# A change to a kernel

A Trainium2 kernel in raw Bass for eight cores. Each change is traced through the code before it is run; then its result is given, and at the end why.

## The inputs

From the reference program:

~~~python
D_MODEL = 1024
BATCH = 1
SEQ = 1024
DEPTH = 1
HG_HEADS = 4
HG_DK = 128
HG_DV = 128
HG_W = HG_HEADS * HG_DK
HG_VW = HG_HEADS * HG_DV
HG_CHUNK = 64
SB_HEADS = 8
SB_DH = 64
SB_W = SB_HEADS * SB_DH
DA_HEADS = 4
DA_DH = 64
DA_DV = 2 * DA_DH
DA_QK = DA_HEADS * 2 * DA_DH
DA_W = DA_HEADS * DA_DV
REL_BUCKETS = 32
REL_MAX_DIST = 128
D_FF = 2816
CONV_W = 3
Q_BLOCK = 128
N_BRANCH = 3
RMS_EPS = 1e-6
IN_SPLITS = (HG_W, HG_W, HG_VW, HG_VW,
             SB_W, SB_W, SB_W,
             DA_QK, DA_QK, DA_W,
             N_BRANCH * D_MODEL)
IN_WIDTH = sum(IN_SPLITS)
kernel_name = 'hybrid_hgrn2_stickbreak_diffattn_block'
_drawn_inputs = setup_inputs
def setup_inputs(seed: int = 0) -> dict:
    key = jax.random.key(seed)
    ks = jax.random.split(key, 18)
    def nrm(k, shape, scale):
        return jax.random.normal(k, shape, jnp.float32) * scale
    ff2 = 2 * D_FF
    return {
        'x': nrm(ks[0], (BATCH, SEQ, D_MODEL), 1.0),
        'attn_norm_w': 1.0 + nrm(ks[1], (DEPTH, D_MODEL), 0.05),
        'w_in': nrm(ks[2], (DEPTH, D_MODEL, IN_WIDTH), D_MODEL ** -0.5),
        'hgrn_lower_bounds': nrm(ks[3], (DEPTH, HG_W), 0.5),
        'hgrn_onorm_w': 1.0 + nrm(ks[4], (DEPTH, HG_DV), 0.05),
        'w_hgrn_out': nrm(ks[5], (DEPTH, HG_VW, D_MODEL), HG_VW ** -0.5),
        'w_sb_out': nrm(ks[6], (DEPTH, SB_W, D_MODEL), SB_W ** -0.5),
        'diff_lambda': nrm(ks[7], (DEPTH, 4, DA_DH), 0.1),
        'diff_onorm_w': 1.0 + nrm(ks[8], (DEPTH, DA_DV), 0.05),
        'w_diff_out': nrm(ks[9], (DEPTH, DA_W, D_MODEL), DA_W ** -0.5),
        'rel_bias': nrm(ks[10], (REL_BUCKETS, DA_HEADS), 0.5),
        'w_out': nrm(ks[11], (DEPTH, D_MODEL, D_MODEL), D_MODEL ** -0.5),
        'ffn_norm_w': 1.0 + nrm(ks[12], (DEPTH, D_MODEL), 0.05),
        'w_up': nrm(ks[13], (DEPTH, D_MODEL, ff2), D_MODEL ** -0.5),
        'conv_w': nrm(ks[14], (DEPTH, CONV_W, ff2), CONV_W ** -0.5),
        'conv_b': nrm(ks[15], (DEPTH, ff2), 0.01),
        'w_down': nrm(ks[16], (DEPTH, D_FF, D_MODEL), D_FF ** -0.5),
        'final_norm_w': 1.0 + nrm(ks[17], (D_MODEL,), 0.05),
    }
def setup_inputs(seed=0):
    import zlib
    import numpy as np
    out = dict(_drawn_inputs(seed))
    spreads = {}
    factors = {'hgrn_onorm_w': 3.697, 'conv_b': 8.0, 'diff_onorm_w': 3.813, 'ffn_norm_w': 3.15}
    for name, (base, spread) in spreads.items():
        noise = np.random.default_rng([zlib.crc32(name.encode()), seed]).standard_normal(out[name].shape)
        drawn = base * np.exp(spread * noise) if base else spread * noise
        out[name] = __import__('jax').numpy.asarray(drawn.astype(out[name].dtype))
    for name, factor in factors.items():
        out[name] = (out[name] * factor).astype(out[name].dtype)
    return out
~~~

## The kernel

This version passes the check below. Parts that the changes do not touch are left out, as marked.

~~~python
from contextlib import ExitStack
import math
import numpy as np
import concourse.bass as bass
from concourse import mybir
F32 = mybir.dt.float32
F32R = mybir.dt.float32r
I32 = mybir.dt.int32
ALU = mybir.AluOpType
ACT = mybir.ActivationFunctionType
AX = mybir.AxisListType
CORES = 8
P = 128
S = 1024
D = 1024
KT = D // P
HALF = 512
NT = S // P
HALO = 2
NQ = P + HALO
OWN = slice(HALO, NQ)
HEADS = 4
DH = 64
# ... lines 24 to 26 left out
FT = 2816 // P
DOWN_LAG = 3
EPS = 1e-6
# ... lines 30 to 32 left out
QK_SCALE = DH ** -0.5
# ... lines 34 to 36 left out
EXP_LN = "natural_log_exp_and_others"
CHUNK = P
CHUNKS = S // CHUNK
# ... lines 40 to 48 stand in the diff
ROW = ASC + DESC
HG, SB, DA = range(3)
LEFT, RIGHT, BOTH = range(3)
W_IN = {"hq": 0, "hf": 4, "hv": 8, "hg": 12, "sq": 16, "sk": 20, "sv": 24, "dq": 28, "dk": 32, "dv": 36, "gate": 40}
SLOTS, LATE_SLOTS = 4, 3
RAW_SLOTS, W_RAW, K_RAW, V_RAW, A_RAW = 9, 8, 8, 1, 4
BANKS = 4
# ... lines 56 to 64 left out
def make_units():
# ... lines 66 to 73 left out
    for kind, args in mlp_sequence():
        units.append(("up", args[0] + FT * args[1]) if kind == "up" else ("down", args[0]))
    return units
UNITS = make_units()
AT = {u: n for n, u in enumerate(UNITS)}
def own_after(q):
# ... lines 80 to 92 stand in the diff
def value_cols(half):
    return slice(0, 4 * P) if half == BOTH else slice(2 * P * half, 2 * P * (half + 1))
def make_groups():
    groups = []
    add = lambda kind, args, unit, parts=KT: groups.append((kind, args, AT[unit], parts))
    values = lambda b, w: [add("V", (b, half, i), ("in", W_IN[w] + 2 * (half == RIGHT))) for half, i in value_order(b)]
# ... lines 99 to 105 stand in the diff
        for h in range(2):
            add("F", (u, h), col("hf", u))
    values(SB, "sv")
    for u in range(4):
        if u == 0:
            add("Q", (SB, u), col("sq", u))
        add("K", (SB, u, 0), col("sk", u))
# ... lines 113 to 132 left out
GROUPS = make_groups()
GROUP_AT = {(kind, args): g for g, (kind, args, _, _) in enumerate(GROUPS)}
def last_unit(g, part):
# ... lines 136 to 142 stand in the diff
        return 1 if args[-1] == 1 and part == parts - 1 else 0
    if kind == "y":
        return 1 if args[1] % 2 == 1 and part == parts - 1 else 0
    return 1 if part == parts - 1 else 0
def used_events():
    at = {AT["down", f]: ("down_ps", f + 1) for f in range(FT)}
    for g, (_, _, unit, parts) in enumerate(GROUPS):
        for i in range(last_unit(g, parts - 1)):
# ... lines 151 to 154 left out
def is_split(n):
    kind, *args = UNITS[n]
    parts = ("hv", "hf", "sv", "sk", "dv", "dk")
# ... lines 158 to 160 left out
LATE = SPLIT_OF[AT["down", 0]]
def before(i):
    size, first = (SLOTS, 0) if i < LATE else (LATE_SLOTS, LATE)
# ... lines 164 to 173 left out
def make_order():
    order = []
    state = {"split": 0, "used": 0, "part": 0, "hi": 0}
    waiting, consumed = [], set()
    def parts_of(*names, together=1):
        out = []
        for first in range(0, len(names), together):
            block = names[first:first + together]
            counts = [1 if name[0] == "down" else GROUPS[GROUP_AT[name]][3] for name in block]
            for part, name in [(part, name) for part in range(counts[0]) for name in block]:
                down, parts = name[0] == "down", counts[0]
                g = None if down else GROUP_AT[name]
                steps = [("down",) + name[1] if down else ("mm", g, part)]
                state["part"] += KT if down else 1
                unit, count = (AT["down", name[1][0]], 1) if down else (GROUPS[g][2], last_unit(g, part))
# ... lines 189 to 191 left out
                at = state["split"]
                if state["part"] - state["hi"] >= HI_GAP and at < len(SPLITS):
                    if state["used"] > (AT["branch", DA, KT // 2 - 1] if before(at) is None else before(at)):
                        steps.append(("hi", at))
                        waiting.append((state["part"] + (LO_LAG if at >= LATE else 0), at))
                        state["split"] += 1
                        state["hi"] = state["part"]
                while waiting and waiting[0][0] <= state["part"]:
                    steps.append(("lo", waiting.pop(0)[1]))
                if part == parts - 1 and not down:
                    steps.insert(1 if name[0] == "out" else len(steps), ("evac", g))
                out.append(steps)
        return out
    def run(parts, between=()):
        between = list(between)
        for n, steps in enumerate(parts):
            while between and between[0][0] <= n:
# ... lines 209 to 260 stand in the diff
    order.append(("hg_gate",))
    run(parts_of(("F", (0, 0)), ("F", (0, 1))))
    for u in range(1, HEADS):
        run(parts_of(("F", (u, 0)), ("F", (u, 1))),
# ... lines 265 to 316 left out
SIG_TILES = ((0, 2 * KT), (2 * KT, 3 * KT))
NZ, NE, NS, NW = 5, 2, 3, 3
C_SLOTS = 4
# ... lines 320 to 322 left out
def make_places():
    step_at = {}
    for at, step in enumerate(ORDER):
        step_at[step] = at
    group_end = {}
    for g, (_, _, unit, parts) in enumerate(GROUPS):
        for i in range(last_unit(g, parts - 1)):
# ... lines 330 to 336 stand in the diff
    for count, at in ((RAW_SLOTS, lambda i: 0),
                      (W_RAW, lambda i: group_end[SPLITS[LATE - SLOTS + i // 2]]),
                      (K_RAW, lambda i: step_at["da_logits", HEADS - 1, 1]),
                      (V_RAW, lambda i: step_at["da_pv", HEADS - 1]),
                      (A_RAW, lambda i: step_at["evac", GROUP_AT["y", (DA, KT - 1)]])):
        for i in range(count):
            free.append((at(i), slot))
            slot += 1
    places, issue, last = [], [], 0
# ... lines 346 to 352 stand in the diff
    return places, issue
PLACES, ISSUED_AT = make_places()
def product(eng, out, a_hi, a_lo, b_hi, b_lo, start, stop):
    eng.matmul(out, a_hi, b_hi, start=start, stop=False, skip_group_check=True)
    eng.matmul(out, a_hi, b_lo, start=False, stop=False, skip_group_check=True)
    return eng.matmul(out, a_lo, b_hi, start=False, stop=stop, skip_group_check=True)
def f32(ap):
    return ap.bitcast(F32)
def at_least(eng, sem, value):
    if value > 0:
        eng.wait_ge(sem, value)
class Sems(dict):
    def __init__(self, nc, names):
# ... lines 366 to 372 stand in the diff
qe_e qe_ok inter_ps intra_ps o_ok
fin_sq fin_ss fin_ln fin_r fin_rg fin_o
mask_ok z_ok zc_ok cap_ok e_ok l_ok sp_ok sp_hi sp_lo tri_ok rest_ok sarg_ok w_ok w_hi w_lo pv_ok so_hi
# ... lines 376 to 380 left out
def program(nc, dram, out):
    with ExitStack() as outer:
# ... lines 383 to 386 left out
        def sb(ctx, name, shape, dt=F32):
            return ctx.enter_context(nc.sbuf_tensor(name, shape, dt))
# ... lines 389 to 396 left out
        ones = sb(stay, "ones", [P, P])
        small = sb(stay, "small", [P, 64])
        normw = small[:, 0:2 * KT].rearrange("p (n k) -> p n k", n=2)
        eps, hg_onorm, da_onorm, neg_lam = (small[:, 2 * KT + i:2 * KT + 1 + i] for i in range(4))
        sel = small[:, 2 * KT + 4:2 * KT + 6]
        lam2 = small[:, 30:32]
# ... lines 403 to 409 stand in the diff
        tmp = sb(stay, "tmp", [P, 4, NQ])
        def filler(ctx, name, columns):
            sb(ctx, name, [P, columns])
        region_a, region_b = ExitStack(), ExitStack()
        hT = sb(region_a, "hT", [P, KT, 2, S], F32R)
        with ExitStack() as plain:
            v_plain = sb(plain, "v_plain", [P, NT, 2, 4 * P])
        v = sb(region_b, "v", [P, NT, 2, 4 * P], F32R)
# ... lines 418 to 424 stand in the diff
        with ExitStack() as hg:
            hge = sb(hg, "hg_e", [P, S])
            logf = sb(hg, "hg_logf", [P, S])
# ... lines 428 to 457 left out
        bias = sb(region_a, "da_bias", [P, 2, S])
# ... lines 459 to 497 left out
        bank = lambda b: ps[b // 2][:, (b % 2) * HALF:(b % 2 + 1) * HALF]
        T0, T1 = ps[2], ps[3]
        keys = lambda u: (k01, k23)[u // 2][:, u % 2]
# ... lines 501 to 507 stand in the diff
        xslot = lambda l: (hge[:, 0:HALF], hge[:, HALF:S], logf[:, 0:HALF])[l % 3]
        kq = logf[:, HALF:S]
        flat = lambda ap: ap.rearrange("p c t -> p (c t)")
        def ring(i, part):
            return W[:, i % SLOTS, part] if i < LATE else W_late[:, (i - LATE) % LATE_SLOTS, part]
        def raw_of(n):
            slot = PLACES[n]
            for tiles, count in ((raw, RAW_SLOTS), (raw_w, W_RAW), (raw_k, K_RAW), (raw_v, V_RAW), (raw_a, A_RAW)):
                if slot < count:
                    return tiles[:, slot]
                slot -= count
        def x_of(q):
            return xr[X_SLOT[q]][:]
        def x_loaded(eng, q):
            eng.wait_ge(x_in[X_SLOT[q]], 16 if q < X_SLOTS else 32)
# ... lines 523 to 527 left out
        def out_wait(eng, g):
            count = sum(is_plain(n) == is_plain(g) for n in range(g + 1))
            eng.wait_ge(s["values_out" if is_plain(g) else "evacuated"], count)
# ... lines 531 to 542 left out
        def fin_tiles(b):
            if b == HG:
                return hg_o, tmp[:, 0:HEADS], by_head(logf[:, 0:HEADS * NQ])
            return da_o[:], by_head(lg[:, 0, 0:HEADS * NQ]), by_head(lg[:, 1, 0:HEADS * NQ])
        @block.sync
        def _(sp):
# ... lines 549 to 556 stand in the diff
                earlier = [m for m in range(n) if PLACES[m] == slot]
                if earlier:
# ... lines 559 to 565 stand in the diff
                    used_wait(sp, SPLITS[LATE - SLOTS + (slot - RAW_SLOTS) // 2])
                elif slot >= RAW_SLOTS + W_RAW + K_RAW + V_RAW:
                    sp.wait_ge(s["m_sum"], 2 * KT)
                elif slot >= RAW_SLOTS + W_RAW + K_RAW:
                    sp.wait_ge(s["da_pv"], HEADS)
                elif slot >= RAW_SLOTS:
                    sp.wait_ge(s["lg_ps"], 1 + 2 * HEADS)
                if n >= IN_FLIGHT:
                    raw_loaded(sp, n - IN_FLIGHT)
                sp.dma_start(raw_of(n), dram["weights"][n]).then_inc(raw_in[n % IN_FLIGHT], 16)
            def load_bias(u):
                if u >= 2:
                    sp.wait_ge(s["lg_ok"], 1 + 4 * (u - 1))
                src = bias_rows[u, 2:2 + PAST]
                src = bass.AP(src.tensor, src.offset, [[1, P], [1, PAST]])
                sp.dma_start(bias[:, u % 2, P:S], src).then_inc(s[f"head_in{u % 2}"], 16)
# ... lines 582 to 590 stand in the diff
                             (ident[:], dram["ident"])):
                sp.dma_start(dst, src).then_inc(s["rows_in"], 16)
            loaded = SLOTS
            for at, step in enumerate(ORDER):
                kind = step[0]
                if kind == "norm" and step[1] in X_SLOT[X_SLOTS:]:
                    load_x(X_SLOT.index(step[1], X_SLOTS))
                elif kind == "rows":
                    sp.wait_ge(s["row_ok"], 3)
                    sp.dma_start(bias_rows, rowmask[:]).then_inc(s["rows_out"], 16)
                elif kind == "hg_gate":
                    sp.wait_ge(s["rows_out"], 16)
                    sp.wait_ge(s["hT_lo"], CHUNKS)
                    sp.dma_start(levels[:], dram["hg_levels"]).then_inc(s["levels_in"], 16)
                elif kind == "sb_setup":
                    sp.wait_ge(s["fin_o"], 1)
                    sp.dma_start(mask_raw[:], dram["sb_masks"]).then_inc(s["sb_const_in"], 16)
                elif kind == "da_load":
                    sp.wait_ge(s["done"], past_k)
# ... lines 610 to 710 left out
        def _(act):
            act.preload_act_table_set(EXP_LN)
            def split_hi(n):
                if hi_by(n) == "act":
                    make_hi(act, n)
                    act.activation(ring(n, 0), raw_of(SPLITS[n]), ACT.Copy).then_inc(s["hi_act"], 1)
            def evacuate(g):
                kind, args = GROUPS[g][:2]
                ps_g = bank(g % BANKS)
                if kind == "V":
                    b, half, i = args
                    act.wait_ge(s["done"], g + 1)
                    if b == SB and (half, i) in ((LEFT, 0), (BOTH, 2)):
                        act.wait_ge(s["state_ps"], 2 if half == LEFT else HEADS)
                    if b == DA and i == 0:
                        act.wait_ge(s["pv_ok"], 2 * NT if half == LEFT else HEADS * NT)
                    cols = value_cols(half)
# ... lines 728 to 736 stand in the diff
                        act.activation(v[:, i, 0, cols], ps_g, ACT.Copy).then_inc(s["v_hi"], 1)
                elif kind == "K":
                    b, u, h = args
                    act.wait_ge(s["done"], g + 1)
                    if b == SB:
                        act.wait_ge(s["fin_o"], 1)
                        at_least(act, s["z_ok"], NT * (u - 1))
# ... lines 744 to 747 left out
                    act.activation(slot[:, 0, cols], ps_g, ACT.Copy).then_inc(s["v_hi"], 1)
                elif kind == "F":
# ... lines 750 to 752 left out
                    act.wait_ge(s["done"], g + 1)
                    at_least(act, s["turned"], u)
                    act.activation(hge[:, cols], ps_g, ACT.Abs).then_inc(s["abs_ok"], 1)
                    act.wait_ge(s["abs_ok"], n + 1)
                    act.activation(hge[:, cols], hge[:, cols], ACT.Exp, scale=-1.0).then_inc(s["exp_ok"], 1)
# ... lines 758 to 766 left out
                elif kind == "Q" and args[0] == SB:
# ... lines 768 to 772 left out
                    for h in range(2):
                        rows, cols = slice(DH * h, DH * (h + 1)), slice(NQ * h, NQ * (h + 1))
                        act.activation(q_bd[rows, u % 2, 0, cols], ps_g[rows, 0:NQ], ACT.Copy,
                                       scale=QK_SCALE).then_inc(s["q_hi"], 1)
                elif kind == "Q" and args[0] == DA:
# ... lines 778 to 781 left out
                    for h in range(2):
                        rows = slice(DH * h, DH * (h + 1))
                        act.activation(hq[rows, u, 0, 8 * h + u:8 * h + u + 5:4], ps_g[rows, 0:HALO], ACT.Copy,
                                       scale=QK_SCALE).then_inc(s["q_hi"], 1)
# ... lines 786 to 791 left out
            def up(n):
                if n < 2 * FT:
# ... lines 794 to 798 left out
                    act.activation(c[:, f % C_SLOTS, i], bank(g % BANKS)[:, OWN], ACT.Identity, bias=taps[:, 3:4],
                                   scale=taps[:, 2:3]).then_inc(s["c0_ok"], 1)
# ... lines 801 to 808 left out
            def finish(b, part):
# ... lines 810 to 826 left out
                for i in range(2):
                    act.activation(r[:, 2 * i:2 * i + 2], bank(4 + i)[:, 0:2 * NQ].rearrange("p (h q) -> p h q", h=2), ACT.Ln,
                                   bias=eps, scale=1.0 / P).then_inc(s["fin_ln"], 1)
                act.wait_ge(s["fin_ln"], 2 * n)
                act.activation(r, r, ACT.Exp, scale=-0.5).then_inc(s["fin_r"], 1)
            def stick(k):
# ... lines 833 to 841 left out
                if k < K:
                    act.wait_ge(s["cap_ok"], k + 1)
                    act.activation(e[:, k % NE], e[:, k % NE], ACT.Exp).then_inc(s["e_ok"], 1)
                    act.wait_ge(s["e_ok"], k + 1)
                    act.activation(e[:, k % NE], e[:, k % NE], ACT.Ln, bias=1.0).then_inc(s["l_ok"], 1)
                i = k - PV
                if i >= 0 and i % NT == NT - 1:
                    u = i // NT
                    act.wait_ge(s["pv_ok"], i + 1)
                    for h in range(2):
                        rows, cols = slice(DH * h, DH * (h + 1)), slice(NQ * h, NQ * (h + 1))
                        act.activation(oT[SB][rows, u], bank(7)[rows, cols], ACT.Copy).then_inc(s["so_hi"], 1)
            for step in ORDER:
# ... lines 855 to 861 left out
                elif kind == "sq":
                    q = args[0]
                    x_loaded(act, q)
# ... lines 865 to 875 stand in the diff
                elif kind == "own":
                    act.wait_ge(s["y_ok"], normed(1))
                    for i in range(HALO):
                        act.activation(h_own[:, :, 1 - i:2 - i], xr[1][:, :, i:i + 1], ACT.Copy).then_inc(s["own_ok"], 1)
                elif kind == "rows":
                    act.wait_ge(s["lam_step"], 2)
                    act.activation(lam2, lam2, ACT.Exp).then_inc(s["lam_step"], 1)
                elif kind == "root":
# ... lines 884 to 894 stand in the diff
                    act.wait_ge(s["y_ok"], normed(q))
                    act.activation(hT[:, :, 0, CHUNK * q:CHUNK * (q + 1)], x_of(q), ACT.Copy).then_inc(s["hT_hi"], 1)
                elif kind == "hg_gate":
                    act.wait_ge(s["rows_out"], 16)
                    act.wait_ge(s["hT_lo"], CHUNKS)
                    out_wait(act, g_of("G", HG, 3))
# ... lines 901 to 951 left out
                elif kind == "sig":
                    first, end = SIG_TILES[args[0]]
# ... lines 954 to 980 left out
        def _(dve):
# ... lines 982 to 986 left out
            def evacuate(g):
                kind, args = GROUPS[g][:2]
                ps_g = bank(g % BANKS)
                if is_plain(g):
                    return
                if kind == "V" or kind == "K":
                    dve.wait_ge(s["v_hi"], HI_GROUPS.index(g) + 1)
                    if kind == "V":
                        b, half, i = args
# ... lines 996 to 1182 left out
            for step in ORDER:
# ... lines 1184 to 1194 left out
                    dve.tensor_tensor(squares[:, 0:4], squares[:, 0:4], squares[:, 4:8], ALU.add).then_inc(s["sq_half"], 1)
# ... lines 1196 to 1198 left out
                elif kind == "xw":
                    q = args[0]
                    x_q = x_of(q)
                    dve.wait_ge(s["sq_ok"], q + 1)
                    if q == 0:
                        dve.wait_ge(s["const_in"], 16)
                    dve.tensor_tensor(x_q, x_q, small[:, 0:KT].rearrange("p (k o) -> p k o", o=1).to_broadcast([P, KT, CHUNK]),
                                      ALU.mult).then_inc(s["xw_ok"], 1)
                elif kind == "rows":
# ... lines 1208 to 1217 left out
                    dve.wait_ge(s["lam_step"], 3)
                    dve.tensor_tensor(neg_lam, lam2[:, 1:2], lam2[:, 0:1], ALU.subtract).then_inc(s["lam_step"], 1)
                    dve.wait_ge(s["lam_step"], 4)
# ... lines 1221 to 1231 stand in the diff
                    q = args[0]
                    cols = slice(CHUNK * q, CHUNK * (q + 1))
                    dve.wait_ge(s["hT_hi"], normed(q))
                    dve.tensor_tensor(hT[:, :, 1, cols], x_of(q), f32(hT[:, :, 0, cols]),
                                      ALU.subtract).then_inc(s["hT_lo"], 1)
# ... lines 1237 to 1243 left out
                elif kind == "hg_diag":
                    dve.wait_ge(s["hg_x"], HEADS)
                    out_wait(dve, g_of("Q", HG, HEADS - 1))
# ... lines 1247 to 1305 left out
                elif kind == "norm3":
                    dve.wait_ge(s["final_in"], 16)
                    for half in range(2):
                        cols = slice(HALF * half, HALF * (half + 1))
                        dve.wait_ge(s["sq3_ok"], half + 1)
# ... lines 1311 to 1313 left out
                    dve.tensor_scalar(y3[:, 0:HALF], y3[:, 0:HALF], r3, None, ALU.mult).then_inc(s["y3_dve"], 1)
        @block.tensor
        def _(pe):
# ... lines 1317 to 1328 stand in the diff
                first, last = part == 0, part == parts - 1
                ps_g = bank(g % BANKS)
# ... lines 1331 to 1344 stand in the diff
                    if b == HG and first:
                        pe.wait_ge(s["hT_lo"], normed(i))
                    rows = slice(P * i, P * (i + 1))
                    slot = SPLIT_OF[n] % SLOTS
                    tiles = 4 if half == BOTH else 2
                    w_hi, w_lo = (W[:, slot:slot + tiles, w, part] for w in range(2))
                    mm = product(pe, ps_g[:, 0:tiles * P], hT[:, part, 0, rows], hT[:, part, 1, rows], w_hi, w_lo, first, last)
# ... lines 1352 to 1355 left out
                elif kind in ("Q", "G", "gate"):
                    if first:
                        pe.wait_ge(s["own_ok"], 3)
# ... lines 1359 to 1378 left out
            def down(f):
                n, last = AT["down", f], f == FT - 1
# ... lines 1381 to 1392 left out
            def stick(k):
# ... lines 1394 to 1428 left out
                if i >= 0:
                    u, j = divmod(i, NT)
                    pe.wait_ge(s["w_lo"], i + 1)
                    if j == 0:
                        at_least(pe, s["so_hi"], 2 * u)
                        out_wait(pe, g_of("V", SB, *((BOTH, NT - 1) if u < 2 else (RIGHT, 1))))
# ... lines 1435 to 1438 left out
            for step in ORDER:
                kind, args = step[0], step[1:]
                if kind == "mm":
                    part_of(*args)
# ... lines 1443 to 1459 stand in the diff
                elif kind == "rows":
                    pe.wait_ge(s["rows_in"], 64)
                    pe.wait_ge(s["ln_ok"], CHUNKS)
# ... lines 1463 to 1466 left out
                elif kind == "hg_turn":
                    u = args[0]
                    if u == 0:
                        pe.wait_ge(s["row_ok"], 3)
                        pe.wait_ge(s["ln_ok"], CHUNKS)
                    pe.wait_ge(s["tiny_ok"], 2 * u + 2)
                    at_least(pe, s["krow_ok"], u)
                    pe.matmul(bank(7)[0:1, 0:P], k128[:, u:u + 1], ident[:], start=True, stop=True,
                              skip_group_check=True).then_inc(s["krow_ps"], 1)
                    pe.wait_ge(s["hg_x"], u + 1)
                    at_least(pe, s["xT_ok"], u)
                    for i in range(1, NT):
                        mm = pe.transpose(T0[:, P * (i - 1):P * i], hge[:, P * i:P * (i + 1)], ident[:])
                    mm.then_inc(s["turned"], 1)
                elif kind == "hg_state":
# ... lines 1482 to 1488 stand in the diff
                        pe.matmul(bank(6)[:, 0:P], xT[:, i - 1], v_plain[:, i, 0, cols], start=i == 1, stop=i == NT - 1,
                                  skip_group_check=True)
                    pe.wait_ge(s["krow_ok"], u + 1)
                    pe.matmul(bank(6)[:, P:2 * P], krow[:], v_plain[0:1, 1, 0, cols], start=True, stop=True,
                              skip_group_check=True).then_inc(s["state_ps"], 1)
                elif kind == "hg_halo":
                    u = args[0]
                    pe.wait_ge(s["s128_ok"], u + 1)
                    if u == 0:
                        out_wait(pe, g_of("Q", HG, HEADS - 1))
                    at = 2 * P + 2 * u
                    pe.matmul(bank(7)[:, at:at + 1], S129[:], q_halo[:, u, 0:1], start=True, stop=True, skip_group_check=True)
                    pe.matmul(bank(7)[:, at + 1:at + 2], S128[:, u], q_halo[:, u, 1:2], start=True, stop=True,
                              skip_group_check=True).then_inc(s["halo_ps"], 1)
                elif kind == "hg_diag_mm":
                    pe.wait_ge(s["kq_ok"], 1)
                    pe.wait_ge(s["xT_ok"], HEADS)
                    pe.matmul(bank(4), ones[:], kq, start=True, stop=True).then_inc(s["step_ps"], 1)
                elif kind == "hg_mm":
# ... lines 1508 to 1513 left out
                    for u in range(HEADS):
                        mm = pe.matmul(bank(4 + (l + 1) % 2)[:, P * u:P * (u + 1)], x[:, u], x[:, u], start=True, stop=True,
                                       skip_group_check=True)
                    mm.then_inc(s["step_ps"], 1)
                elif kind == "hg_inter_mm":
                    pe.wait_ge(s["qe_ok"], 1)
                    pe.wait_ge(s["s128_ok"], HEADS)
                    for u in range(HEADS):
                        mm = pe.matmul(bank(6)[:, P * u:P * (u + 1)], S128[:, u], by_head(kq)[:, u], start=True, stop=True,
                                       skip_group_check=True)
# ... lines 1524 to 1560 left out
                elif kind == "da_logits":
# ... lines 1562 to 1564 left out
                    for q_part, k_part in ((0, 0), (0, 1), (1, 0)):
                        for i in range(2):
                            rows = slice(DH * i, DH * (i + 1))
# ... lines 1568 to 1604 left out
    own = (key >= query).astype(np.float32)
# ... lines 1606 to 1611 left out
    sb = np.concatenate([eye, own, 1 - own, past, 1 - past, neg.reshape(P, -1)], axis=1).astype(np.float32)
# ... lines 1613 to 1645 left out
    small = np.concatenate([norms.reshape(P, 2 * KT), np.full((P, 1), EPS, np.float32), a["hgrn_onorm_w"].T, a["diff_onorm_w"].T,
                            np.zeros((P, 1), np.float32), const.pop("sel")], axis=1)
# ... lines 1648 to 1656 left out
    for core in range(CORES):
        first = P * core
        earlier = x[:first][::-1]
        rows = np.concatenate([x[first:first + P], earlier, np.zeros((PAST - first, D), x.dtype)])
        own = np.concatenate([rows[P:P + HALO][::-1], rows[:P]])
# ... lines 1662 to 1672 left out
    own = [r.results[core]["out0"] for core in range(CORES)]
    return np.ascontiguousarray(np.concatenate(own))[None]
~~~

## The check

Each version is built for the chip and then run in the instruction-level simulator with its race detector on. The run must end, and the outputs must be finite and agree with the reference within bounds. A version can fail by a data race, a semaphore race, a deadlock, NaN or inf, wrong values, a read of memory that it has not written, or a refusal by the build. The simulator fills memory that was never written with NaN and refuses most reads of bytes that still belong to an earlier tile. The race detector takes semaphore waits and drains, with what follows from them, as order. Queue order serves between TensorE's matmuls and transposes, except in the row-tile case below; on another engine it does not order a compute instruction's write after an earlier compute instruction's read, whatever the distance. It also counts as data races, when nothing orders them, two engines on one PSUM bank and 32-partition quadrant, reads included; two matmuls from different row tiles of one tiling mode into one bank and quadrant; and two Pool instructions in which different Q7 cores both read or both write the same 16 partitions, the cores being counted from each operand's start partition. A wait on an engine's compute instruction covers its earlier compute instructions. Most reads of SBUF or PSUM bytes last written under another tensor's name are refused, padding included.

## Change 1, to the kernel above

~~~diff
--- before.py
+++ after.py
@@ -40,9 +40,10 @@
 X_SLOTS = 5
 PARTIAL = 2
 ROWS_AT = 6
-OWN_FIRST, OWN_BETWEEN = 3, 4
-X_SLOT = (0, 1, 2, 3, 4, 1, 0, 2)
-NORMS = (1, 2, 3, 0, 4, 5, 6, 7)
+RAW_CHUNKS = 2
+OWN_FIRST, OWN_BETWEEN = 4, 3
+X_SLOT = (0, 1, 2, 3, 4, 2, 3, 0)
+NORMS = (2, 3, 0, 4, 1, 5, 6, 7)
 PAST = S - P
 ASC = S + 1
 DESC = 2 * P - 1
@@ -80,13 +81,11 @@
     units = [(kind, u) for kind in "QG" for u in range(4)]
     at = q - OWN_FIRST
     return units[at:at + 1] if 0 <= at < OWN_BETWEEN else units[OWN_BETWEEN:] if q == CHUNKS - 1 else []
-def rooted(q):
-    return (2, 1)[q] if q < 2 else q + 1
 def normed(q):
     return NORMS.index(q) + 1
 def value_order(b):
     if b == HG:
-        return [(half, i) for i in range(NT) for half in ((BOTH,) if 0 < i < NT - 1 else (LEFT, RIGHT))]
+        return [(half, i) for i in range(NT) for half in ((LEFT, RIGHT) if i < RAW_CHUNKS else (BOTH,))]
     if b == DA:
         return [(half, i) for half in (LEFT, RIGHT) for i in range(NT)]
     return [(LEFT, i) for i in range(2)] + [(BOTH, i) for i in range(2, NT)] + [(RIGHT, i) for i in range(2)]
@@ -99,7 +98,7 @@
     col = lambda w, u: ("in", W_IN[w] + u)
     for q in range(CHUNKS):
         for half in [half for half, i in value_order(HG) if i == q]:
-            add("V", (HG, half, q), ("in", W_IN["hv"] + 2 * (half == RIGHT)), KT if q else 2 * KT)
+            add("V", (HG, half, q), ("in", W_IN["hv"] + 2 * (half == RIGHT)), KT if q >= RAW_CHUNKS else 2 * KT)
         for kind, u in own_after(q):
             add(kind, (HG, u), col("hq" if kind == "Q" else "hg", u))
     for u in range(4):
@@ -136,7 +135,7 @@
     kind, args, unit, parts = GROUPS[g]
     if kind == "V":
         b, half, i = args
-        ends = {(HG, LEFT, NT - 1): 2, (HG, RIGHT, NT - 1): 2, (SB, BOTH, NT - 1): 2, (SB, RIGHT, 1): 2, (DA, LEFT, NT - 1): 2,
+        ends = {(HG, BOTH, NT - 1): 4, (SB, BOTH, NT - 1): 2, (SB, RIGHT, 1): 2, (DA, LEFT, NT - 1): 2,
                 (DA, RIGHT, NT - 1): 2}
         return ends.get(args, 0) if part == parts - 1 else 0
     if kind in ("F", "K"):
@@ -209,52 +208,44 @@
                 order.append(between.pop(0)[1])
             order.extend(steps)
         order.extend(step for _, step in between)
-    def run_chunk(blocks, first=(), middle=(), second=()):
-        if len(blocks) == 2:
-            run(blocks[0], first)
-            order.extend(middle)
-            run(blocks[1], second)
-        else:
-            run(blocks[0], [(at // 2, step) for at, step in first] + [(KT // 2, step) for step in middle]
-                + [(KT // 2 + at // 2, step) for at, step in second])
     def wide(steps):
         return [(at if at <= 16 else 16 + (at - 16) // 2 if at <= 112 else at - 48, step) for at, step in steps]
     values = lambda b: parts_of(*[("V", (b, half, i)) for half, i in value_order(b)])
     state["split"] = SLOTS
-    order.extend([("sq", 0), ("xw", 0), ("add", 0), ("hi", 0), ("lo", 0), ("sq", 1), ("add", 1), ("xw", 1), ("hi", 1)])
+    order.extend([("sq", 0), ("xw", 0), ("add", 0), ("hi", 0), ("lo", 0), ("hi", 1), ("lo", 1), ("sq", 1), ("add", 1), ("xw", 1)])
     leaving = []
     for q in range(CHUNKS):
         chunk = [half for half, i in value_order(HG) if i == q]
         blocks = [parts_of(("V", (HG, half, q))) for half in chunk] + [parts_of((kind, (HG, u))) for kind, u in own_after(q)]
         evacs = [step for parts in blocks for steps in parts for step in steps if step[0] == "evac"]
         blocks = [[[step for step in steps if step[0] != "evac"] for steps in parts] for parts in blocks]
+        at = lambda n, *steps: [(n, step) for step in steps]
         if q == 0:
-            run(blocks[0], [(8, ("column",)), (8, ("sum", 0))] + [(13, step) for step in (
-                ("sum", 1), ("root", 1), ("column_root",), ("root", 0), ("y", 1), ("lo", 1), ("norm", 1), ("own", 1), ("hi", 2), ("sq", 2),
-                ("lo", 2), ("hi", 3), ("add", 2), ("xw", 2), ("lo", 3), ("sq", 3))])
-            run(blocks[1])
+            run(blocks[0], at(8, ("column", 0), ("sum", 0)))
+            run(blocks[1], at(0, ("column_root", 0), ("root", 0), ("hi", 2), ("lo", 2), ("hi", 3), ("lo", 3), ("sq", 2), ("add", 2), ("xw", 2))
+                + at(8, ("column", 1), ("sum", 1), ("column_root", 1), ("root", 1), ("sq", 3)))
         elif q == 1:
-            run_chunk(blocks[:len(chunk)], [(4, ("sum", 2)), (4, ("root", 2)), (4, ("y", 2)), (4, ("norm", 2))],
-                      [("add", 3), ("xw", 3)] + leaving + [("sq", 4)],
-                      [(5, ("sum", 3)), (5, ("root", 3)), (5, ("y", 3)), (5, ("norm", 3)), (5, ("add", 4))])
+            run(blocks[0], at(10, ("sum", 2), ("root", 2), ("y", 2), ("add", 3), ("norm", 2)))
+            order.extend(leaving + [("xw", 3)])
+            run(blocks[1], at(12, ("sum", 3), ("root", 3), ("y", 3), ("sq", 4)))
+        elif q == 2:
+            run(blocks[0], at(0, ("y", 0), ("norm", 3), *leaving, ("norm", 0), ("own", 0), ("add", 4), ("xw", 4), ("sq", 5)))
         else:
-            if q + 2 < CHUNKS:
-                order.append(("xw", q + 2))
-            if q == 2:
-                order.extend([("y", 0), ("norm", 0), ("own", 0)])
-            elif q + 1 < CHUNKS:
-                order.extend([("root", q + 1), ("y", q + 1), ("norm", q + 1)])
-            order.extend(leaving)
-            if q + 3 < CHUNKS:
-                order.extend([("sq", q + 3), ("add", q + 3)])
-            run_chunk(blocks[:len(chunk)], [(4, ("rows",))] * (q == ROWS_AT), (), [(6, ("sum", q + 2))] * (q + 2 < CHUNKS))
-            if q == CHUNKS - 1:
-                order.extend(evacs[:2])
-                for parts, step in zip(blocks[2:], evacs[2:]):
-                    run(parts)
-                    order.append(step)
-                break
-            for parts in blocks[len(chunk):]:
+            steps = [("sum", q + 1), ("root", q + 1), ("y", q + 1)] if q + 1 < CHUNKS else []
+            steps += [("y", 1)] if q == 3 else []
+            steps += [("norm", q + 1)] if q + 1 < CHUNKS else []
+            steps += [("norm", 1), ("own", 1)] if q == 3 else []
+            steps += [("add", q + 2), ("xw", q + 2)] if q + 2 < CHUNKS else []
+            steps += [("sq", q + 3)] if q + 3 < CHUNKS else []
+            run(blocks[0], at(0, *leaving) + at(4 if q == 4 else 2, *steps) + at(6, ("rows",)) * (q == ROWS_AT))
+        if q == CHUNKS - 1:
+            order.extend(evacs[:1])
+            for parts, step in zip(blocks[1:], evacs[1:]):
+                run(parts)
+                order.append(step)
+            break
+        if q >= RAW_CHUNKS:
+            for parts in blocks[1:]:
                 run(parts)
         leaving = evacs
     order.append(("wait_start",))
@@ -330,7 +321,7 @@
             group_end[unit + i] = step_at["mm", g, parts - 1]
     def released(n):
         if n < SLOTS:
-            return max(step_at["lo", n], step_at["mm", GROUP_AT["V", (HG, n // 2, 0)], 2 * KT - 1])
+            return max(step_at["lo", n], step_at["mm", GROUP_AT["V", (HG, n // 2, RAW_CHUNKS - 1)], 2 * KT - 1])
         return step_at["lo", SPLIT_OF[n]] if is_split(n) else group_end[n]
     slot = 0
     free = []
@@ -346,7 +337,7 @@
     for n in range(len(UNITS)):
         at, slot = min(free)
         free.remove((at, slot))
-        last = max(last, at, step_at["norm", 1] if n == SLOTS else 0)
+        last = max(last, at, step_at["norm", 2] if n == SLOTS else 0)
         places.append(slot)
         issue.append(last)
         free.append((max(released(n), last), slot))
@@ -366,7 +357,7 @@
         super().__init__((name, nc.alloc_semaphore(name)) for name in names.split())
 SIGNALS = """
 const_in rows_in sb_const_in done evacuated hi_act hi_pool lo_dve lo_pool
-sq_ok sq_half sq_sum_ok xw_ok ss_ok ln_ok rstd_ok col_step y_ok hT_hi hT_lo ones_ok own_ok own_in head_in0 head_in1 halo_in levels_in x_own_in final_in
+sq_ok sq_half sq_sum_ok xw_ok ss_ok ln_ok rstd_ok col_ps col_ln col_ok y_ok hT_hi hT_lo ones_ok own_ok own_in head_in0 head_in1 halo_in levels_in x_own_in final_in
 v_hi values_out q_hi zeroed
 sg_ok abs_ok exp_ok lnf_ok logf_ok tiny_ok scan_ok arg_ok hg_x krow_ps turned krow_ok
 xT_ok state_ps s129_ok s128_ok halo_ps kq_ok step_ps lev_d lev_e lev_x keep_ok
@@ -403,7 +394,7 @@
         mx, sm, rs = (small[:, 32 + 2 * i:34 + 2 * i] for i in range(3))
         rl = small[:, 38:39]
         nm = small[:, 39:41]
-        column = small[:, 56:57]
+        column = small[:, 56:56 + RAW_CHUNKS]
         ss3, r3 = small[:, 46:48], small[:, 48:49]
         half_mx = small[:, 49:53].rearrange("p (h i) -> p h i", h=2)
         hmx, hnm, hsm, hrs, hsgn = (small[0:16, 41 + i:42 + i] for i in range(5))
@@ -418,7 +409,7 @@
         with ExitStack() as start:
             xr = [sb(start, f"xr{i}", [P, KT, CHUNK]) for i in range(X_SLOTS)]
             sq = sb(start, "sq", [P, 2, KT, CHUNK])
-            rstd = sb(start, "rstd", [P, 3, CHUNK])
+            rstd = sb(start, "rstd", [P, 2 + RAW_CHUNKS, CHUNK])
             rowmask = sb(start, "rowmask", [HEADS, ROW])
             hot = sb(start, "hot", [BUCKETS, ROW + HEADS])
             lam4 = sb(start, "lam4", [P, 4, DH])
@@ -501,7 +492,7 @@
         block = outer.enter_context(nc.Block())
         s = sem
         g_of = lambda kind, *args: GROUP_AT[kind, args]
-        root_of = lambda q: rstd[:, q % 2 if q else 2]
+        root_at = lambda q: 2 + q if q < RAW_CHUNKS else q % 2
         past_k = g_of("K", DA, 3, 1) + 1
         lead = lambda ap: ap.rearrange("p h q -> p (h q)")
         halves = lambda ap, l: ap.rearrange("p (b two t) -> p b two t", two=2, t=P >> (l + 1))
@@ -549,8 +540,8 @@
             def load_x(q):
                 if q >= X_SLOTS:
                     sp.wait_ge(s["hT_lo"], normed(X_SLOT[q]))
-                    if X_SLOT[q] < 2:
-                        sp.wait_ge(s["own_ok"], 2 if X_SLOT[q] == 1 else 3)
+                    if X_SLOT[q] == 0:
+                        sp.wait_ge(s["own_ok"], 1)
                 sp.dma_start(x_of(q), dram["x"][q]).then_inc(x_in[X_SLOT[q]], 16)
             def load_unit(n):
                 slot = PLACES[n]
@@ -559,7 +550,7 @@
                     if is_split(earlier[-1]):
                         split_wait(sp, SPLIT_OF[earlier[-1]])
                         if earlier[-1] < SLOTS:
-                            sp.wait_ge(s["done"], g_of("V", HG, earlier[-1] // 2, 0) + 1)
+                            sp.wait_ge(s["done"], g_of("V", HG, earlier[-1] // 2, RAW_CHUNKS - 1) + 1)
                     else:
                         used_wait(sp, earlier[-1])
                 elif RAW_SLOTS <= slot < RAW_SLOTS + W_RAW:
@@ -582,9 +573,10 @@
             load_x(0)
             sp.dma_start(small[:, 0:2 * KT + 6], dram["small"]).then_inc(s["const_in"], 16)
             load_unit(0)
+            load_unit(1)
             load_x(1)
-            for n in range(1, SLOTS):
-                load_unit(n)
+            load_unit(2)
+            load_unit(3)
             for q in range(2, X_SLOTS):
                 load_x(q)
             for dst, src in ((hot[:], dram["hot"]), (rowmask[:], dram["row_mask"]), (lam4[:], dram["lam"]),
@@ -728,9 +720,9 @@
                     ps_g = ps_g[:, 0:cols.stop - cols.start]
                     if b == SB and i == 0 and half == LEFT:
                         act.wait_ge(s["zeroed"], 2)
-                    if b == HG and i == 0:
-                        act.wait_ge(s["col_step"], 3)
-                        act.activation(v_plain[:, 0, 0, cols], ps_g, ACT.Identity, scale=column).then_inc(s["values_out"], 1)
+                    if b == HG and i < RAW_CHUNKS:
+                        act.wait_ge(s["col_ok"], i + 1)
+                        act.activation(v_plain[:, i, 0, cols], ps_g, ACT.Identity, scale=column[:, i:i + 1]).then_inc(s["values_out"], 1)
                     elif b != SB:
                         act.activation(v_plain[:, i, 0, cols], ps_g, ACT.Copy).then_inc(s["values_out"], 1)
                     else:
@@ -865,11 +857,13 @@
                     at_least(act, s["ss_ok"], q - 1)
                     act.activation(sq[:, q % 2], x_of(q), ACT.Square).then_inc(s["sq_ok"], 1)
                 elif kind == "column_root":
-                    act.wait_ge(s["col_step"], 1)
+                    q = args[0]
+                    r = column[:, q:q + 1]
+                    act.wait_ge(s["col_ps"], q + 1)
                     act.wait_ge(s["const_in"], 16)
-                    act.activation(column, bank(6)[:, 0:1], ACT.Ln, bias=eps, scale=1.0 / D).then_inc(s["col_step"], 1)
-                    act.wait_ge(s["col_step"], 2)
-                    act.activation(column, column, ACT.Exp, scale=-0.5).then_inc(s["col_step"], 1)
+                    act.activation(r, bank(6 + q)[:, 0:1], ACT.Ln, bias=eps, scale=1.0 / D).then_inc(s["col_ln"], 1)
+                    act.wait_ge(s["col_ln"], q + 1)
+                    act.activation(r, r, ACT.Exp, scale=-0.5).then_inc(s["col_ok"], 1)
                 elif kind == "own" and args[0] == 0:
                     act.wait_ge(s["y_ok"], normed(0))
                     act.activation(h_own[:, :, OWN], xr[0][:], ACT.Copy).then_inc(s["own_ok"], 1)
@@ -884,11 +878,11 @@
                     q = args[0]
                     act.wait_ge(s["ss_ok"], q + 1)
                     act.wait_ge(s["const_in"], 16)
-                    if q > 2:
+                    if q - 2 >= RAW_CHUNKS:
                         act.wait_ge(s["y_ok"], normed(q - 2))
-                    r = root_of(q)
+                    r = rstd[:, root_at(q)]
                     act.activation(r, bank(4 + q % 2)[:, 0:CHUNK], ACT.Ln, bias=eps, scale=1.0 / D).then_inc(s["ln_ok"], 1)
-                    act.wait_ge(s["ln_ok"], rooted(q))
+                    act.wait_ge(s["ln_ok"], q + 1)
                     act.activation(r, r, ACT.Exp, scale=-0.5).then_inc(s["rstd_ok"], 1)
                 elif kind == "norm":
                     q = args[0]
@@ -1221,11 +1215,11 @@
                     dve.tensor_scalar(neg_lam, neg_lam, -LAM_INIT, None, ALU.add).then_inc(s["lam_step"], 1)
                 elif kind == "y":
                     q = args[0]
-                    x_q, at = x_of(q), q % 2 if q else 2
-                    dve.wait_ge(s["rstd_ok"], rooted(q))
+                    x_q, at = x_of(q), root_at(q)
+                    dve.wait_ge(s["rstd_ok"], q + 1)
                     dve.wait_ge(s["xw_ok"], q + 1)
-                    if q == 0:
-                        dve.wait_ge(s["done"], g_of("V", HG, 1, 0) + 1)
+                    if q < RAW_CHUNKS:
+                        dve.wait_ge(s["done"], g_of("V", HG, RIGHT, q) + 1)
                     dve.tensor_tensor(x_q, x_q, rstd[:, at:at + 1].to_broadcast([P, KT, CHUNK]),
                                       ALU.mult).then_inc(s["y_ok"], 1)
                 elif kind == "norm":
@@ -1317,12 +1311,12 @@
             def own_product(g, n, kt, moving, first, last):
                 return pe.matmul(bank(g % BANKS)[:, 0:NQ], raw_of(n)[:, kt], moving, start=first, stop=last, skip_group_check=True)
             def raw_values(g, part):
-                unit, k = GROUPS[g][2] + part // KT, part % KT
+                unit, k, q = GROUPS[g][2] + part // KT, part % KT, GROUPS[g][1][2]
                 if k == 0:
                     raw_loaded(pe, unit)
-                    pe.wait_ge(s["xw_ok"], 1)
+                    pe.wait_ge(s["xw_ok"], q + 1)
                 cols = slice(P * (part // KT), P * (part // KT + 1))
-                return pe.matmul(bank(g % BANKS)[:, cols], x_of(0)[:, k], raw_of(unit)[:, k], start=k == 0, stop=k == KT - 1,
+                return pe.matmul(bank(g % BANKS)[:, cols], x_of(q)[:, k], raw_of(unit)[:, k], start=k == 0, stop=k == KT - 1,
                                  skip_group_check=True)
             def part_of(g, part):
                 kind, args, n, parts = GROUPS[g]
@@ -1331,14 +1325,14 @@
                 if first:
                     if g >= BANKS:
                         out_wait(pe, g - BANKS)
-                if kind == "V" and args[0] == HG and args[2] == 0:
+                if kind == "V" and args[0] == HG and args[2] < RAW_CHUNKS:
                     mm = raw_values(g, part)
                 elif first:
                     if is_split(n):
                         split_wait_all(SPLIT_OF[n] + (0 if kind != "V" else 3 if args[1] == BOTH else 1))
                     else:
                         raw_loaded(pe, n)
-                if kind == "V" and args[0] == HG and args[2] == 0:
+                if kind == "V" and args[0] == HG and args[2] < RAW_CHUNKS:
                     pass
                 elif kind == "V":
                     b, half, i = args
@@ -1443,17 +1437,18 @@
                 elif kind == "down":
                     down(*args)
                 elif kind == "column":
+                    q = args[0]
                     pe.wait_ge(s["ones_ok"], 1)
-                    pe.wait_ge(s["sq_sum_ok"], 1)
+                    pe.wait_ge(s["sq_sum_ok"], q + 1)
                     for i in range(PARTIAL):
-                        mm = pe.matmul(bank(6)[:, 0:1], sq[:, 0, i], ones[:, 0:1], start=i == 0, stop=i == PARTIAL - 1)
-                    mm.then_inc(s["col_step"], 1)
+                        mm = pe.matmul(bank(6 + q)[:, 0:1], sq[:, q, i], ones[:, 0:1], start=i == 0, stop=i == PARTIAL - 1,
+                                       skip_group_check=True)
+                    mm.then_inc(s["col_ps"], 1)
                 elif kind == "sum":
                     q = args[0]
                     pe.wait_ge(s["ones_ok"], 1)
                     pe.wait_ge(s["sq_sum_ok"], q + 1)
-                    if q > 1:
-                        pe.wait_ge(s["ln_ok"], max(rooted(0), q - 1))
+                    at_least(pe, s["ln_ok"], q - 1)
                     for i in range(PARTIAL):
                         mm = pe.matmul(bank(4 + q % 2)[:, 0:CHUNK], ones[:], sq[:, q % 2, i], start=i == 0, stop=i == PARTIAL - 1)
                     mm.then_inc(s["ss_ok"], 1)
@@ -1482,7 +1477,7 @@
                     u = args[0]
                     cols = slice(P * u, P * (u + 1))
                     if u == 0:
-                        out_wait(pe, g_of("V", HG, RIGHT, NT - 1))
+                        out_wait(pe, g_of("V", HG, BOTH, NT - 1))
                     pe.wait_ge(s["xT_ok"], u + 1)
                     at_least(pe, s["s128_ok"], u)
                     for i in range(1, NT):
~~~

### Trace

1. The hunks, in order.
- Constants: `RAW_CHUNKS = 2`, `OWN_FIRST, OWN_BETWEEN = 4, 3`, `X_SLOT = (0, 1, 2, 3, 4, 2, 3, 0)`, `NORMS = (2, 3, 0, 4, 1, 5, 6, 7)`.
- `rooted` removed; `value_order(HG)` gives LEFT/RIGHT for chunks 0, 1 and BOTH for 2..7.
- `make_groups`: 2*KT parts for chunks 0, 1. `last_unit`: (HG, BOTH, 7) ends 4 units.
- `make_order`: steps for q = 0..7 rewritten, `run_chunk` gone.
- `released`, `issue`: chunk index 1, and `norm 2` for unit 4.
- Semaphores: `col_step` becomes `col_ps`, `col_ln`, `col_ok`.
- `column` is `small[:, 56:58]`; `rstd` has 4 slots; `root_at` replaces `root_of`.
- SP: `load_x` waits, unit reuse wait, initial load order.
- ACT: evacuation of raw chunks, `column_root`, `root`. DVE: `y`. PE: `raw_values`, `column` into banks 6 and 7, `sum`, `hg_state` wait.

2. Group numbers. Chunk 0 is g 0, 1; chunk 1 is g 2, 3; V2 = 4, V3 = 5, V4 = 6, Q0 = 7, V5 = 8, Q1 = 9, V6 = 10, Q2 = 11, V7 = 12, Q3 = 13, G0..G3 = 14..17. `own_after(7)` returns `units[3:]`, five groups. The old list had ten V groups for HG and so has the new one, so bank parity afterwards is kept. The loop emits the groups in this order, so `done` counts agree.

3. Do the bank waits `out_wait(pe, g - BANKS)` close a cycle? g 4 needs evac 0, placed by `order.extend(leaving + ...)` in q = 1. V3 needs evac 1, the same. V4 needs evac 2 and Q0 evac 3, both placed in q = 2. V7 needs evac 8 (q = 6), Q3 needs evac 9 (q = 6), G0 needs evac 10, put at 0 in q = 7. G2 (16) needs evac 12, from `evacs[:1]`; G3 needs evac 13, appended after Q3. No cycle.

4. Order of the counted steps. `sq`: 0, 1, then 2, 3 (q=0), 4 (q=1), 5, 6, 7. `add` and `xw`: 0, 1, 2, 3, 4, then q+2. `sum` and `root`: 0, 1, 2, 3, 4..7 ascending. So `ln_ok >= q + 1`, `rstd_ok >= q + 1` and `sq_sum_ok >= q + 1` name the right chunk without `rooted`. `y`: 2, 3 (q=1), 0 (q=2), 4, 1 (q=3), 5, 6, 7, which is `NORMS`; `norm` steps follow the same order. `normed` is therefore right for `y_ok`, `hT_hi` and `hT_lo`.

5. Are x slots overwritten too early? SP handles `norm` steps 2, 3, 0, for which `X_SLOT.index(step[1], X_SLOTS)` gives chunks 5, 6, 7. Chunk 5 waits `hT_lo >= 1` (chunk 2's last reader), chunk 6 `>= 2`, chunk 7 `>= 3` plus `own_ok >= 1`. `own 0` (q=2) precedes `own 1` (q=3) on ACT, so the first increment is `own 0`, the reader of `xr[0]`. PE reads of slot 0 end before `y 0` by `done >= g 1 + 1`. Slot 1 is never reloaded, and `own 1` reads `xr[1]` after `y_ok >= 5`. Closed.

6. Does SP block at `norm 0` on something it must feed? `own 0` needs `y 0`, which needs `done >= 2`, `rstd_ok >= 1`, `xw_ok >= 1`; these use units 0..3 and x 0, loaded in the prologue. Closed. `sq 5` in q = 2 needs chunk 5, whose load needs only `norm 2`, in q = 1.

7. First chunks. PE: V(LEFT,0) waits `xw_ok >= 1`; at part 8 `column 0`, `sum 0` wait `sq_sum_ok >= 1`. ACT then `column_root 0`, `root 0`, `sq 2` with `ss_ok >= 1`. At part 8 of RIGHT, `column 1`, `sum 1`; ACT `sq 3` waits `ss_ok >= 2`. `column q` precedes `sum q` on PE, so a wait on `ss_ok` covers the column matmul's read of `sq[:, q]` too. At part 10 of LEFT,1, `sum 2` needs `add 2` and `ln_ok >= 1`; both earlier. V2 needs `hT_lo >= 1`, from `norm 2`. DVE's sequence y2, add3, norm2, xw3, y3, y0, norm3 always waits on earlier ACT steps. No deadlock.

8. Later trips. q = 3: `sum 4` waits `sq_sum_ok >= 5` (`add 4`, q=2) and `ln_ok >= 3`; `y 1` waits `done >= 4`, past. q = 6: `sum 7`, `root 7` at 2, then `rows` at 6, whose PE wait `ln_ok >= CHUNKS` is met by the preceding `root 7`. q = 7 adds no chunk step; its Q3 and G need `own_ok >= 3`, met in q = 3.

9. `rstd`: slots 2, 3 for chunks 0, 1, then 0, 1 alternating. `root 4` waits `y_ok >= normed(2) = 1`, root 5 `>= 2`, root 6 `>= 4`, root 7 `>= 6`: each is the previous reader. Slots 2 and 3 are never rewritten.

10. PSUM. `sum q` writes bank 4 + q%2 after `ln_ok >= q - 1`, the read by `root q-2`. Bank 7 is new for `column 1`; ACT reads it after `col_ps >= 2`. Could `krow` or `rows` collide with that read? Both PE steps wait `ln_ok >= CHUNKS`, and `root 7` follows `column_root 1` on ACT, so the read is covered. A bank × quadrant shared by two engines is the collision the Trainium skill warns of in PSUM; the waits separate them here.

11. `column`: offsets 56:58 against `half_mx` ending at 53; `small` has 64 columns and the printed views leave 57 free. Ln then waits `col_ln >= q + 1`, Exp raises `col_ok`, and the evacuation waits `col_ok >= i + 1`. Values are x·w·W times rsqrt per token, tokens being the output partitions: the right scale, once.

12. Does `y 1` normalise before the raw product reads? It waits `done >= g(RIGHT,1) + 1 = 4`. `raw_values` waits `xw_ok >= q + 1`. In one bank the second unit's `start=True` clears has-written bits only, on disjoint finished columns; the PSUM page of the Trainium skill says data stay.

13. Weights. Raw units 0, 1 feed LEFT and 2, 3 feed RIGHT; reuse waits `done` of (half `n // 2`, chunk 1), the last raw reader, plus the split wait. `released` uses the same group's part 15, which exists with 2*KT parts. BOTH starts at chunk 2 with `SPLIT_OF[n] + 3`, all four splits, emitted in q = 0. The ring is released by V7 with four units, unit base 0 (`half == RIGHT` is false).

14. Space: `rstd` grows by 512 bytes in `start`, shifting `rowmask`, `hot`, `lam4`. The total cannot be formed. Which later tensors lie over them is left out; the printed first users `hg_gate` and `levels` wait `rows_out >= 16` and `hT_lo >= CHUNKS`. No printed early write falls there.

15. Left-out lines could still name `rooted`, `col_step` or (HG, RIGHT, 7); the printed uses are all replaced, `hg_state` included.

16. Weighing: no fault was found. The riskiest access is the chunk 7 load over `xr[0]`, closed by `own_ok >= 1` with `hT_lo >= 3`; next is bank 7, closed by `ln_ok >= CHUNKS`. The remaining doubt is the shifted `start` region. The forecast is that the version passes.

Verdict before the run: it passes the check (chance of passing: 80 in 100).

### Result

The version passed the check. It also gave the right result on a Trainium2 chip.

## Why change 1 passed

A near version failed with a data race:

~~~text
PsumBankConflict: PSUM bank conflict (core 0): PE WRITE(ps3) and the earlier Activation READ(ps3) both use PSUM bank 6, partitions 0-31, and nothing orders them: the earlier instruction is Activation instruction #5 and engine PE is only synchronized with Activation instructions through #4.
Prior Instruction I-983 : ACT Activation wait:S[const_in]>=16 out=[dt.float32@small_set+56:[[64, 128], [1, 1]]] in=[dt.float32@ps3_set:[[1024, 128], [1, 1]], dt.float32@small_set+16:[[64, 128], [1, 1]], 0.0009765625, 0] func=ActivationFunctionType.Ln  update:S[col_ln]++1
[cut]
~~~

From that version to this one:

~~~diff
--- before.py
+++ after.py
@@ -862,5 +862,5 @@
                     act.wait_ge(s["col_ps"], q + 1)
                     act.wait_ge(s["const_in"], 16)
-                    act.activation(r, bank(6)[:, q:q + 1], ACT.Ln, bias=eps, scale=1.0 / D).then_inc(s["col_ln"], 1)
+                    act.activation(r, bank(6 + q)[:, 0:1], ACT.Ln, bias=eps, scale=1.0 / D).then_inc(s["col_ln"], 1)
                     act.wait_ge(s["col_ln"], q + 1)
                     act.activation(r, r, ACT.Exp, scale=-0.5).then_inc(s["col_ok"], 1)
@@ -1442,5 +1442,5 @@
                     pe.wait_ge(s["sq_sum_ok"], q + 1)
                     for i in range(PARTIAL):
-                        mm = pe.matmul(bank(6)[:, q:q + 1], sq[:, q, i], ones[:, 0:1], start=i == 0, stop=i == PARTIAL - 1,
+                        mm = pe.matmul(bank(6 + q)[:, 0:1], sq[:, q, i], ones[:, 0:1], start=i == 0, stop=i == PARTIAL - 1,
                                        skip_group_check=True)
                     mm.then_inc(s["col_ps"], 1)
~~~

The riskiest place is `("column", 1)`, which PE reaches in the second block of chunk 0 while ACT may still be in `("column_root", 0)`. Before its matmuls PE waits only for `ones_ok` and `s["sq_sum_ok"], q + 1`. That covers ACT through `sq 1`, which is ordered before `column_root 0`. No wait on `col_ln` or `ln_ok` comes earlier on PE: `at_least(pe, s["ln_ok"], q - 1)` adds none for sums 0 and 1.

What keeps it right is `bank(6 + q)[:, 0:1]`: column 1 is written in bank 7 while the Ln reads bank 6.

The near version used `bank(6)[:, q:q + 1]` in both places. Its message names the ACT Ln writing `small_set+56` and raising `col_ln`, so `column_root 0`, as Activation #5, with PE synchronized only through #4. The line of the PE instruction is cut from the message, but the diff identifies it: `column 1` is the only PE write that it moves out of bank 6, and the fault goes with it. Separate columns did not help, because the rule, given by the checker's text and the PSUM page, is bank by quadrant, reads included.

Within each column, `col_ps >= q + 1` orders the read after its own write. Later users of bank 7, such as the `krow_ps` matmul, wait `ln_ok >= CHUNKS`, and `root 7` follows `column_root 1` on ACT.

The trace in hindsight. Step 10 carried the forecast only in part. It closed bank 7 against `krow` and `rows`, but never tested `column 1` against the read by `column_root 0`; "the waits separate them here" holds for the accesses that share a bank, but no wait separates that pair, which only the different banks keep apart. Step 16 accordingly ranks the chunk 7 load first and closes bank 7 by `ln_ok >= CHUNKS`.

Step 13 is false in "all four splits, emitted in q = 0": splits 0 and 1 are emitted before the loop, and only 2 and 3 in q = 0. Its conclusion is unaffected.

Steps 14 and 15 rested on left-out lines; the pass settles both doubts for the check, and the right result on the chip agrees. The counts in steps 2 to 9 recompute correctly.

To carry over. When a change repeats a small PSUM result per chunk, check whether the next TensorE write waits for the other engine's read of the previous result; without such a wait, give each its own bank, since separate columns of one bank still conflict in the same quadrant.
